# Attention stage: the window value product of the previous block spread over three units, with its result passes moved later

A Trainium2 kernel in raw Bass, reviewed for correctness before it was run.

## The reference

~~~python
import jax, jax.numpy as jnp
from jax import lax
import numpy as np
D_MODEL = 2048
BATCH = 1
SEQ = 1024
DEPTH = 1
MEM_LEN = 256
MIX_WIDTH = D_MODEL
A_WIDTH = MIX_WIDTH // 2
A_HEAD_DIM = 128
A_HEADS = A_WIDTH // A_HEAD_DIM
CONV_K = 5
CHUNK = 64
B_WIDTH = MIX_WIDTH // 4
B_HEAD_DIM = 64
B_Q_HEADS = B_WIDTH // B_HEAD_DIM
B_KV_HEADS = B_Q_HEADS // 4
WINDOW = 128
C_WIDTH = MIX_WIDTH // 4
C_HEADS = 4
C_HEAD_DIM = C_WIDTH // C_HEADS
ROPE_THETA = 10000.0
EPS = 1e-6
IN_SIZES = (A_WIDTH, A_WIDTH, A_WIDTH, A_WIDTH, A_HEADS, A_HEADS, A_HEADS, A_HEADS,
            B_WIDTH, B_KV_HEADS * B_HEAD_DIM, B_KV_HEADS * B_HEAD_DIM, B_WIDTH,
            C_WIDTH, C_WIDTH)
IN_WIDTH = sum(IN_SIZES)
kernel_name = "hybrid_deltanet_swa_sink_memxattn_layer"
F32 = jnp.float32
def rms_norm(t, w):
    tf = t.astype(F32)
    y = tf * lax.rsqrt(jnp.mean(tf * tf, axis=-1, keepdims=True) + EPS)
    return (y * w.astype(F32)).astype(t.dtype)
def l2_norm(t):
    tf = t.astype(F32)
    return tf * lax.rsqrt(jnp.sum(tf * tf, axis=-1, keepdims=True) + EPS)
def rope(t):
    seq, d = t.shape[1], t.shape[-1]
    inv = ROPE_THETA ** (-jnp.arange(0, d, 2, dtype=F32) / d)
    ang = jnp.arange(seq, dtype=F32)[:, None] * inv[None, :]
    cos = jnp.cos(ang)[None, :, None, :]
    sin = jnp.sin(ang)[None, :, None, :]
    tf = t.astype(F32)
    t1, t2 = tf[..., : d // 2], tf[..., d // 2:]
    return jnp.concatenate([t1 * cos - t2 * sin, t2 * cos + t1 * sin], axis=-1).astype(t.dtype)
def centred_depthwise_conv(t, w):
    c = t.shape[-1]
    pad = CONV_K // 2
    return lax.conv_general_dilated(
        t, w.astype(t.dtype)[:, None, :], window_strides=(1,), padding=[(pad, pad)],
        dimension_numbers=("NWC", "WIO", "NWC"), feature_group_count=c)
def gated_delta_rule_chunked(q, k, v, g, beta):
    bsz, seq, nh, dk = q.shape
    dv = v.shape[-1]
    n = seq // CHUNK
    def to_chunks(t):
        t = t.astype(F32).reshape((bsz, n, CHUNK, nh) + t.shape[3:])
        return jnp.moveaxis(t, 3, 1)
    q = to_chunks(q) * (dk ** -0.5)
    k, v, g, beta = to_chunks(k), to_chunks(v), to_chunks(g), to_chunks(beta)
    gc = jnp.cumsum(g, axis=-1)
    idx = jnp.arange(CHUNK)
    incl = idx[:, None] >= idx[None, :]
    strict = idx[:, None] > idx[None, :]
    diff = gc[..., :, None] - gc[..., None, :]
    decay = jnp.where(incl, jnp.exp(jnp.where(incl, diff, 0.0)), 0.0)
    kb = k * beta[..., None]
    vb = v * beta[..., None]
    a = -jnp.where(strict, jnp.einsum('bhncd,bhnkd->bhnck', kb, k) * decay, 0.0)
    def fwd_sub(i, tm):
        row = tm[..., i, :]
        return tm.at[..., i, :].set(row + jnp.einsum('...j,...jk->...k', row, tm))
    tinv = lax.fori_loop(1, CHUNK, fwd_sub, a) + jnp.eye(CHUNK, dtype=F32)
    u = jnp.einsum('bhnck,bhnkd->bhncd', tinv, vb)
    w = jnp.einsum('bhnck,bhnkd->bhncd', tinv, kb * jnp.exp(gc)[..., None])
    qk = jnp.einsum('bhncd,bhnkd->bhnck', q, k) * decay
    q_dec = q * jnp.exp(gc)[..., None]
    k_dec = k * jnp.exp(gc[..., -1:] - gc)[..., None]
    chunk_decay = jnp.exp(gc[..., -1])
    xs = tuple(jnp.moveaxis(t_, 2, 0) for t_ in (u, w, qk, q_dec, k_dec, chunk_decay))
    def step(state, xs_i):
        u_i, w_i, qk_i, qd_i, kd_i, cd_i = xs_i
        v_new = u_i - jnp.einsum('bhcd,bhde->bhce', w_i, state)
        o = (jnp.einsum('bhcd,bhde->bhce', qd_i, state)
             + jnp.einsum('bhck,bhke->bhce', qk_i, v_new))
        state = state * cd_i[..., None, None] + jnp.einsum('bhcd,bhce->bhde', kd_i, v_new)
        return state, o
    s0 = jnp.zeros((bsz, nh, dk, dv), F32)
    _, o = lax.scan(step, s0, xs)
    return jnp.transpose(o, (1, 0, 3, 2, 4)).reshape(bsz, seq, nh, dv)
def windowed_gqa_with_sink(q, k, v, sink):
    bsz, seq, hq, d = q.shape
    hkv = k.shape[2]
    grp = hq // hkv
    nb = seq // WINDOW
    qb = q.reshape(bsz, nb, WINDOW, hkv, grp, d)
    def band(t):
        tp = jnp.pad(t, ((0, 0), (WINDOW, WINDOW), (0, 0), (0, 0)))
        tp = tp.reshape(bsz, nb + 2, WINDOW, hkv, d)
        return jnp.concatenate([tp[:, :-2], tp[:, 1:-1], tp[:, 2:]], axis=2)
    kw, vw = band(k), band(v)
    s = jnp.einsum('bnqhgd,bnkhd->bnhgqk', qb, kw).astype(F32) * (d ** -0.5)
    i = jnp.arange(WINDOW)
    j = jnp.arange(3 * WINDOW)
    blk = jnp.arange(nb)
    rel = j[None, :] - WINDOW - i[:, None]
    kpos = blk[:, None] * WINDOW - WINDOW + j[None, :]
    mask = (jnp.abs(rel) <= WINDOW)[None] & ((kpos >= 0) & (kpos < seq))[:, None, :]
    mask = mask[None, :, None, None]
    s = jnp.where(mask, s, -jnp.inf)
    sink_l = sink.astype(F32).reshape(1, 1, hkv, grp, 1, 1)
    m = jnp.maximum(jnp.max(s, axis=-1, keepdims=True), sink_l)
    p = jnp.exp(s - m)
    p = p / (jnp.sum(p, axis=-1, keepdims=True) + jnp.exp(sink_l - m))
    o = jnp.einsum('bnhgqk,bnkhd->bnqhgd', p.astype(v.dtype), vw)
    return o.reshape(bsz, seq, hq, d)
def memory_cross_attention(q, k, v):
    d = q.shape[-1]
    s = jnp.einsum('bshd,bmhd->bhsm', q, k).astype(F32) * (d ** -0.5)
    p = jax.nn.softmax(s, axis=-1)
    return jnp.einsum('bhsm,bmhd->bshd', p.astype(v.dtype), v)
def hybrid_layer(h, mem, norm_w, w_in, conv_w_a, a_log_fwd, a_log_bwd, dt_bias_fwd,
                 dt_bias_bwd, o_norm_a, q_norm_b, k_norm_b, sink_b, mem_norm_w, w_mem_kv,
                 q_norm_c, k_norm_c, w_out):
    bsz, seq, _ = h.shape
    hn = rms_norm(h, norm_w)
    proj = hn @ w_in.astype(hn.dtype)
    (qa, ka, va, za, alpha_f, alpha_b, beta_f, beta_b,
     qb, kb, vb, zb, qc, zc) = jnp.split(proj, np.cumsum(IN_SIZES)[:-1].tolist(), axis=-1)
    qkv = jax.nn.silu(centred_depthwise_conv(jnp.concatenate([qa, ka, va], axis=-1), conv_w_a))
    qa, ka, va = jnp.split(qkv, 3, axis=-1)
    qa = l2_norm(qa.reshape(bsz, seq, A_HEADS, A_HEAD_DIM))
    ka = l2_norm(ka.reshape(bsz, seq, A_HEADS, A_HEAD_DIM))
    va = va.reshape(bsz, seq, A_HEADS, A_HEAD_DIM).astype(F32)
    g_f = -jnp.exp(a_log_fwd.astype(F32)) * jax.nn.softplus(alpha_f.astype(F32) + dt_bias_fwd.astype(F32))
    g_b = -jnp.exp(a_log_bwd.astype(F32)) * jax.nn.softplus(alpha_b.astype(F32) + dt_bias_bwd.astype(F32))
    bt_f = jax.nn.sigmoid(beta_f.astype(F32))
    bt_b = jax.nn.sigmoid(beta_b.astype(F32))
    flip = lambda t: jnp.flip(t, axis=1)
    o_fwd = gated_delta_rule_chunked(qa, ka, va, g_f, bt_f)
    o_bwd = flip(gated_delta_rule_chunked(flip(qa), flip(ka), flip(va), flip(g_b), flip(bt_b)))
    o_a = rms_norm((o_fwd + o_bwd).astype(h.dtype), o_norm_a).reshape(bsz, seq, A_WIDTH)
    o_a = o_a * jax.nn.silu(za)
    qb = rope(rms_norm(qb.reshape(bsz, seq, B_Q_HEADS, B_HEAD_DIM), q_norm_b))
    kb = rope(rms_norm(kb.reshape(bsz, seq, B_KV_HEADS, B_HEAD_DIM), k_norm_b))
    vb = vb.reshape(bsz, seq, B_KV_HEADS, B_HEAD_DIM)
    o_b = windowed_gqa_with_sink(qb, kb, vb, sink_b).reshape(bsz, seq, B_WIDTH)
    o_b = o_b * jax.nn.silu(zb)
    mn = rms_norm(mem, mem_norm_w)
    kv_m = mn @ w_mem_kv.astype(mn.dtype)
    km, vm = jnp.split(kv_m, 2, axis=-1)
    mlen = mem.shape[1]
    km = rms_norm(km.reshape(bsz, mlen, C_HEADS, C_HEAD_DIM), k_norm_c)
    vm = vm.reshape(bsz, mlen, C_HEADS, C_HEAD_DIM)
    qc = rms_norm(qc.reshape(bsz, seq, C_HEADS, C_HEAD_DIM), q_norm_c)
    o_c = memory_cross_attention(qc, km, vm).reshape(bsz, seq, C_WIDTH)
    o_c = o_c * jax.nn.silu(zc)
    mixed = jnp.concatenate([o_a.astype(h.dtype), o_b.astype(h.dtype), o_c.astype(h.dtype)], axis=-1)
    return h + mixed @ w_out.astype(h.dtype)
def setup_inputs(seed: int = 0) -> dict:
    key = jax.random.key(seed)
    ks = jax.random.split(key, 20)
    nrm = lambda k_, shape: jax.random.normal(k_, shape, F32)
    x = nrm(ks[0], (BATCH, SEQ, D_MODEL))
    mem = nrm(ks[1], (BATCH, MEM_LEN, D_MODEL))
    norm_w = 1.0 + 0.02 * nrm(ks[2], (DEPTH, D_MODEL))
    w_in = nrm(ks[3], (DEPTH, D_MODEL, IN_WIDTH)) * D_MODEL ** -0.5
    conv_w_a = nrm(ks[4], (DEPTH, CONV_K, 3 * A_WIDTH)) * CONV_K ** -0.5
    a_log_fwd = jnp.log(jax.random.uniform(ks[5], (DEPTH, A_HEADS), F32, 1.0, 16.0))
    a_log_bwd = jnp.log(jax.random.uniform(ks[6], (DEPTH, A_HEADS), F32, 1.0, 16.0))
    dt_f = jnp.exp(jax.random.uniform(ks[7], (DEPTH, A_HEADS), F32, jnp.log(1e-3), jnp.log(1e-1)))
    dt_b = jnp.exp(jax.random.uniform(ks[8], (DEPTH, A_HEADS), F32, jnp.log(1e-3), jnp.log(1e-1)))
    dt_bias_fwd = dt_f + jnp.log(-jnp.expm1(-dt_f))
    dt_bias_bwd = dt_b + jnp.log(-jnp.expm1(-dt_b))
    o_norm_a = 1.0 + 0.02 * nrm(ks[9], (DEPTH, A_HEAD_DIM))
    q_norm_b = 1.0 + 0.02 * nrm(ks[10], (DEPTH, B_HEAD_DIM))
    k_norm_b = 1.0 + 0.02 * nrm(ks[11], (DEPTH, B_HEAD_DIM))
    sink_b = 0.5 * nrm(ks[12], (DEPTH, B_Q_HEADS))
    mem_norm_w = 1.0 + 0.02 * nrm(ks[13], (DEPTH, D_MODEL))
    w_mem_kv = nrm(ks[14], (DEPTH, D_MODEL, 2 * C_WIDTH)) * D_MODEL ** -0.5
    q_norm_c = 1.0 + 0.02 * nrm(ks[15], (DEPTH, C_HEAD_DIM))
    k_norm_c = 1.0 + 0.02 * nrm(ks[16], (DEPTH, C_HEAD_DIM))
    w_out = nrm(ks[17], (DEPTH, MIX_WIDTH, D_MODEL)) * MIX_WIDTH ** -0.5
    return {"x": x, "mem": mem, "norm_w": norm_w, "w_in": w_in, "conv_w_a": conv_w_a,
            "a_log_fwd": a_log_fwd, "a_log_bwd": a_log_bwd, "dt_bias_fwd": dt_bias_fwd,
            "dt_bias_bwd": dt_bias_bwd, "o_norm_a": o_norm_a, "q_norm_b": q_norm_b,
            "k_norm_b": k_norm_b, "sink_b": sink_b, "mem_norm_w": mem_norm_w,
            "w_mem_kv": w_mem_kv, "q_norm_c": q_norm_c, "k_norm_c": k_norm_c, "w_out": w_out}
def reference(x, mem, norm_w, w_in, conv_w_a, a_log_fwd, a_log_bwd, dt_bias_fwd, dt_bias_bwd,
              o_norm_a, q_norm_b, k_norm_b, sink_b, mem_norm_w, w_mem_kv, q_norm_c, k_norm_c,
              w_out):
    h = x
    for l in range(DEPTH):
        h = hybrid_layer(h, mem, norm_w[l], w_in[l], conv_w_a[l], a_log_fwd[l], a_log_bwd[l],
                         dt_bias_fwd[l], dt_bias_bwd[l], o_norm_a[l], q_norm_b[l], k_norm_b[l],
                         sink_b[l], mem_norm_w[l], w_mem_kv[l], q_norm_c[l], k_norm_c[l], w_out[l])
    return h
_drawn_inputs = setup_inputs
def setup_inputs(seed=0):
    import zlib
    import numpy as np
    out = dict(_drawn_inputs(seed))
    spreads = {}
    factors = {'norm_w': 4.548,
     'o_norm_a': 22.56,
     'q_norm_b': 22.415,
     'k_norm_b': 23.25,
     'sink_b': 8.0,
     'mem_norm_w': 8.0,
     'q_norm_c': 8.0,
     'k_norm_c': 8.0}
    for name, (base, spread) in spreads.items():
        noise = np.random.default_rng([zlib.crc32(name.encode()), seed]).standard_normal(out[name].shape)
        drawn = base * np.exp(spread * noise) if base else spread * noise
        out[name] = __import__('jax').numpy.asarray(drawn.astype(out[name].dtype))
    for name, factor in factors.items():
        out[name] = (out[name] * factor).astype(out[name].dtype)
    return out
~~~

## The kernel before

This version passed the check below.

Parts that the change does not touch are left out, as marked.

~~~python
from contextlib import ExitStack
import math
import numpy as np
import concourse.bass as bass
from concourse import mybir
ALU = mybir.AluOpType
ACT = mybir.ActivationFunctionType
AX_X = mybir.AxisListType.X
F32 = mybir.dt.float32
F32R = mybir.dt.float32r
P = 128
D_MODEL, SEQ, MEM_LEN = 2048, 1024, 256
KT = D_MODEL // P
HALF = 512
NH = SEQ // HALF
A_HEADS, CONV_K, PAD = 8, 5, 2
CHUNK = 128
NC = SEQ // CHUNK
B_HEADS, B_DIM, WINDOW = 8, 64, 128
C_HEADS = 4
EPS = 1e-6
NEG = -1e30
T_A = 0
T_BQ = 4 * A_HEADS
T_BK = T_BQ + 4
T_BV = T_BK + 1
T_BZ = T_BV + 1
T_CZ = T_BZ + 4
T_GATE = T_CZ + 4
T_CQ = T_GATE + 1
TILES = T_CQ + 4
LEVELS = (2, 4, 8, 16, 32, 64)
class Names:
# ... lines 34 to 36 left out
    def sb(self, name, shape, dt=F32):
        return self.stack.enter_context(self.nc.sbuf_tensor(self.prefix + name, shape, dt))
# ... lines 39 to 42 left out
    def ps(self, name, shape, dt=F32):
        return self.stack.enter_context(self.nc.psum_tensor(self.prefix + name, shape, dt))
    def sem(self, name):
        self.sems.append(self.nc.alloc_semaphore(name=self.prefix + name))
# ... lines 47 to 51 left out
def front_stage(nc, c, args, x_hi, x_lo, proj, kv_scratch, gate_rows, cols, stored):
    UNIT = KT // 2
    MEM_TILES, MEM_UNITS, MEM_PIECES = 8, 16, 4
    PIECES = MEM_PIECES + KT
    SLOTS = 3
    LATE = 12
    FIRST = 3
    EARLY_UNITS = MEM_UNITS + 2 * FIRST
    SK = 3
    RU = 2
    REST = (KT - 2 * SK) // RU
    PU = 2 * REST
    RING = REST
    PAIRS = (TILES - FIRST) // 2
    KINDS = ("cz",) + ("cc", "cz") * (A_HEADS - 1) + ("pp",) * 3 + ("zz",) * 4 + ("gp", "pp")
    GATE_T = T_GATE + 1
    CZ_BEFORE = 4 * A_HEADS
    with ExitStack() as stack:
        n = Names(nc, stack, "pr_")
        SW, RW = SK * P, RU * P
# ... lines 72 to 91 left out
        LOW, HIGH = slice(0, P // 2), slice(P // 2, P)
        early_cols = [slice(b * UNIT * P, (b + 1) * UNIT * P) for b in (3, 0, 1, 2)]
        S_AT = wide - 7 * SW
# ... lines 95 to 287 left out
        def _(pe):
# ... lines 289 to 329 left out
            def block_product(out, a, b, first, last_):
                for j in range(SK):
                    w = slice(a.start + j * P, a.start + (j + 1) * P)
                    hi, lo = b[j]
                    for i, (l, r) in enumerate(((w_lo, hi), (w_hi, lo), (w_hi, hi))):
                        last = pe.matmul(out, l[:, w], r, start=first and j == 0 and i == 0,
                                         stop=last_ and j == SK - 1 and i == 2, skip_group_check=True)
                return last
            def rest_product(out, u, h, first, last_):
                for k in range(RU):
                    w = slice(rest_cols[u].start + k * P, rest_cols[u].start + (k + 1) * P)
                    kk = 2 * SK + RU * (u % REST) + k
                    for i, (l, r) in enumerate(((w_lo, x_hi), (w_hi, x_lo), (w_hi, x_hi))):
                        last = pe.matmul(out, l[:, w], r[:, kk, tok[h]], start=first and k == 0 and i == 0,
                                         stop=last_ and k == RU - 1 and i == 2, skip_group_check=True)
                return last
            def rest_ready(p, u):
# ... lines 347 to 777 left out
def delta_stage(nc, c, proj, gate_rows, cols, args, mixed, stored, kv_scratch, early):
    NT = 2 * NC
    with ExitStack() as stack:
# ... lines 781 to 783 left out
        dec, root = n.sb("dec", [P, NT, P]), n.sb("root", [P, 2, SEQ])
        k_rows, v_rows = n.sb("k_rows", [P, NC, P]), n.sb("v_rows", [P, 2, NC, P])
        neg_all, egc = (n.sb(x, [P, 2, A_HEADS, NC]) for x in ("neg_all", "egc"))
        negc, kdc = (n.sb(x, [P, 2, NC]) for x in ("negc", "kdc"))
# ... lines 788 to 795 left out
        onorm = n.sb("onorm", [P, 1])
        ring, pp, po = n.ps("ring", [P, 4, HALF]), n.ps("pp", [P, 2, HALF]), n.ps("po", [P, 2, HALF])
        masks, neg, one_level, ident = c["masks"], c["neg"], c["level1"], c["ident"]
        l_k, l_q, l_v, l_g, l_z, l_on, l_neg, l_mask = (n.sem(x) for x in ("l_k", "l_q", "l_v", "l_g", "l_z", "l_on", "l_neg", "l_mask"))
# ... lines 800 to 820 left out
        Q_SCALE = P * math.sqrt(EPS)
        L = len(LEVELS)
        LT, LZ = 4 * (L - 1), 4 * L
        KS = 2 * (NC - 1)
# ... lines 825 to 923 left out
        def _(act):
# ... lines 925 to 961 left out
            def value_rows(g, parity, bank):
# ... lines 963 to 965 left out
                for half in range(2):
                    act.wait_ge(e_tr, g * 4 + (half + 3))
                    for i in range(4):
                        chunk = 4 * half + i
                        last = act.activation(v_rows[:, parity, chunk], bank[:, half, bass.ts(i, P)], ACT.Copy,
                                              scale=vscale[:, chunk:chunk + 1])
                    last.then_inc(e_rows, 1)
            def end_squares(f):
# ... lines 974 to 976 left out
                for half in range(2):
                    act.activation(osq[:, bass.ts(half, HALF)], po[:, half], ACT.Square).then_inc(f_sq, 1)
            def end_roots(f):
                for half in range(2):
# ... lines 981 to 985 left out
            def end_take(f):
# ... lines 987 to 989 left out
                for half in range(2):
                    act.activation(fin[:, bass.ts(half, HALF)], po[:, half], ACT.Copy,
                                   scale=onorm[:, 0:1]).then_inc(f_x, 1)
            def take_t(h):
# ... lines 994 to 1073 left out
            act.activation(egc[:], cols[:, 0:2], ACT.Exp).then_inc(e_eg_all, 1)
            key_rows(0, 0, po)
            key_logs(0)
            value_scales(0)
# ... lines 1078 to 1179 left out
        def _(dve):
# ... lines 1181 to 1308 left out
            for half in range(2):
                cols_ = bass.ts(half, HALF)
                dve.scalar_tensor_tensor(fin[:, cols_], po[:, half], onorm[:, 0:1], z[:, parity, cols_],
                                         ALU.mult, ALU.mult).then_inc(f_x, 1)
            dve.wait_ge(f_x, f * 2 + 2)
# ... lines 1314 to 1316 left out
        def _(pe):
# ... lines 1318 to 1389 left out
            def scan_step(h, parity, t):
# ... lines 1391 to 1398 left out
                for direction in range(2):
                    tile = direction * NC + chunk_of(direction, t)
                    out = ring[:, t % 2, bass.ts(direction, P)]
                    last = pe.matmul(out, dt[:, parity, tile], v_rows[:, parity, chunk_of(direction, t)],
                                     start=direction == 0, stop=False,
                                     skip_group_check=True)
                if t > 0:
                    pe.wait_ge(s_sd, h * KS + 2 * t)
                    for direction in range(2):
                        tile = direction * NC + chunk_of(direction, t)
                        last = pe.matmul(ring[:, t % 2, bass.ts(direction, P)], wt[:, tile], state[:, t % 2, direction],
                                         start=False, stop=direction == 1, skip_group_check=True)
                last.then_inc(s_vn, 1)
                if t > 0:
                    for direction in range(2):
                        chunk = chunk_of(direction, t)
                        pe.matmul(po[:, chunk // 4, bass.ts(chunk % 4, P)], state[:, t % 2, direction],
                                  qd[:, parity, direction * NC + chunk], start=False, stop=False, skip_group_check=True)
                pe.wait_ge(s_vd, h * NC + (t + 1))
                if t < NC - 1:
# ... lines 1419 to 1423 left out
                for direction in range(2):
                    chunk = chunk_of(direction, t)
                    last = pe.matmul(po[:, chunk // 4, bass.ts(chunk % 4, P)], vnew[:, t % 2, direction],
                                     pt[:, parity, direction * NC + chunk], start=t == 0, stop=t == NC - 1,
                                     skip_group_check=True)
                last.then_inc(s_o, 1)
            def early_sums(i):
# ... lines 1431 to 1495 left out
            for half in range(2):
                for i in range(4):
                    last = pe.transpose(po[:, half, bass.ts(i, P)], qk[:, 1, bass.ts(4 * half + i, P)], ident[:])
                last.then_inc(e_tr, 1)
            for half in range(2):
# ... lines 1501 to 1522 left out
def attention_stage(nc, c, proj, early, mixed, stored, w_out, first):
    BLK, W = SEQ // P, 3 * P
    U = 5
    LAST = U - 1
    with ExitStack() as stack:
# ... lines 1528 to 1530 left out
        rot_q, qcos, v_in, nsink = (n.sb("rot_q", [P, P]), n.sb("qcos", [P, SEQ]), n.sb("v_in", [P, SEQ]),
                                    n.sb("nsink", [P, 2, 4]))
        v_rows = n.sb("v_rows", [P, BLK + 2, P])
        mem_v = n.sb("mem_v", [P, 2, HALF])
        mem_k = kvt[:, 4:8]
# ... lines 1536 to 1539 left out
        mx, negm, rsum, diff, sinks = (n.sb(x, [P, 2, 4]) for x in ("mx", "negm", "rsum", "diff", "sinks"))
        pt_b, pt_c = n.sb("pt_b", [P, 2, 3, 2, 4, P]), n.sb("pt_c", [P, 2, C_HEADS, P])
        out_b, out_c = n.sb("out_b", [P, 4, P]), n.sb("out_c", [P, 4, P])
        ps = n.ps("ps", [P, 2, 2, HALF])
        tp, po, px = n.ps("tp", [P, 2, HALF]), n.ps("po", [P, HALF]), n.ps("px", [P, HALF])
        l_v, l_q, l_z = (n.sem(x) for x in ("l_v", "l_q", "l_z"))
        p_zero, p_w = n.sem("p_zero"), n.sem("p_w")
        k_v, k_vd, k_mt, k_mk = (n.sem(x) for x in ("k_v", "k_vd", "k_mt", "k_mk"))
        b_rot, b_q, b_mem = (n.sem(x) for x in ("b_rot", "b_q", "b_mem"))
        b_s, b_a, b_m, b_n, b_e, b_es, b_d, b_p = (
            n.sem(x) for x in ("b_s", "b_a", "b_m", "b_n", "b_e", "b_es", "b_d", "b_p"))
        b_t, b_td, b_o, b_res = (n.sem(x) for x in ("b_t", "b_td", "b_o", "b_res"))
        st_b, st_c = n.sem("st_b"), n.sem("st_c")
        m_raw, w_raw = n.sb("m_raw", [P, 4, SEQ]), n.sb("w_raw", [P, 4, HALF])
        o_m, o_w, o_mh, o_ml, o_wh, o_wl = (n.sem(x) for x in ("o_m", "o_w", "o_mh", "o_ml", "o_wh", "o_wl"))
        block = stack.enter_context(nc.Block())
        AHEAD = 2
        LOWEST = -3e38
        def blocks(slot):
            for h in range(BLK):
                slot(h, h % 2, h < BLK - 1, 0 if h == 0 else 2 if h == BLK - 1 else 1)
        def after(h, k):
            return h >= k
        def proj_block(first, h):
            return proj[first:first + 4, :, bass.ds(h * P, P)].rearrange("a p n -> p a n")
        @block.sync
        def _(sp):
            sp.dma_start(v_in[:], proj[T_BV]).then_inc(l_v, 16)
            def load_queries(h, parity):
                if after(h, 2):
                    sp.wait_ge(l_q, h * 32 - 32)
                    sp.wait_ge(b_q, h * 3 - 3)
# ... lines 1572 to 1574 left out
            def load_gates(h, parity):
                if after(h, 1):
                    sp.wait_ge(l_z, h * 32)
                if after(h, 2):
                    sp.wait_ge(b_res, h * 2 - 2)
                sp.dma_start(z_in[:, parity, 0:4], proj_block(T_BZ, h)).then_inc(l_z, 16)
                sp.dma_start(z_in[:, parity, 4:8], proj_block(T_CZ, h)).then_inc(l_z, 16)
# ... lines 1582 to 1588 left out
            def store(h):
                sp.wait_ge(b_res, h * 2 + 1)
                sp.dma_start(mixed[A_HEADS:A_HEADS + 4, :, bass.ds(h * P, P)].rearrange("a p n -> p a n"),
                             out_b[:]).then_inc(st_b, 16)
                sp.wait_ge(b_res, h * 2 + 2)
                sp.dma_start(mixed[A_HEADS + 4:A_HEADS + 8, :, bass.ds(h * P, P)].rearrange("a p n -> p a n"),
                             out_c[:]).then_inc(st_c, 16)
            def slot(h, parity, more, w):
                if h + 2 < BLK:
                    load_queries(h + 2, parity)
                if more:
# ... lines 1600 to 1604 left out
            blocks(slot)
            rows = slice((BLK - 1) * P, BLK * P)
            sp.wait_ge(st_b, 16 * BLK - 16)
            sp.wait_ge(st_c, 16 * BLK - 16)
            sp.wait_ge(b_res, BLK * 2 - 1)
            sp.dma_start(mixed[A_HEADS:A_HEADS + 4, :, rows].rearrange("a p n -> p a n"), out_b[:]).then_inc(stored, 16)
            sp.wait_ge(b_res, BLK * 2)
            sp.dma_start(mixed[A_HEADS + 4:A_HEADS + 8, :, rows].rearrange("a p n -> p a n"), out_c[:]).then_inc(stored, 16)
        @block.gpsimd
        def _(pool):
            pool.memset(v_rows[:, 0], 0.0).then_inc(p_zero, 1)
            pool.memset(v_rows[:, BLK + 1], 0.0).then_inc(p_zero, 1)
        @block.scalar
        def _(act):
# ... lines 1619 to 1621 left out
            for half in range(2):
                act.wait_ge(k_v, half + 1)
                act.activation(v_rows[:, 1 + 4 * half:5 + 4 * half], tp[:, half].rearrange("p (a n) -> p a n", n=P),
                               ACT.Copy).then_inc(k_vd, 1)
            def exps(h, u, odd, parity):
# ... lines 1627 to 1642 left out
            def take_t(h, u):
                if u == 0 and after(h, 2):
                    act.wait_ge(b_o, h * 2 - 3)
                if u == LAST and after(h, 1):
                    act.wait_ge(b_o, h * 2)
                for i in range(2):
                    act.wait_ge(b_t, h * 10 + (2 * u + i + 1))
                    if u < LAST:
                        act.activation(pt_b[:, h % 2, :, i, u], tp[:, i, 0:W].rearrange("p (a n) -> p a n", n=P),
                                       ACT.Copy).then_inc(b_td, 1)
                    else:
                        act.activation(pt_c[:, i], tp[:, i].rearrange("p (a n) -> p a n", n=P),
                                       ACT.Copy).then_inc(b_td, 1)
            def slot(h, parity, more, w):
                for u in range(U):
# ... lines 1658 to 1660 left out
                        exps(h + 1, 0, (parity + U) % 2, 1 - parity)
                    take_t(h, u)
                    if h == 5 and u < 4:
                        act.wait_ge(o_m, 64)
                        act.activation(first["m_hi"][:, u], m_raw[:, u], ACT.Copy).then_inc(o_mh, 1)
                    if h == 6 and u == 0:
                        act.wait_ge(o_w, 16)
                        act.activation(first["w_hi"][:], w_raw[:], ACT.Copy).then_inc(o_wh, 1)
            exps(0, 0, 0, 0)
            blocks(slot)
        @block.vector
        def _(dve):
            dve.tensor_scalar(rot_q[:], rot[:], qw[:, 0:1], None, ALU.mult).then_inc(p_w, 1)
            dve.tensor_scalar(qcos[:], cos[:], qw[:, 0:1], None, ALU.mult).then_inc(p_w, 1)
            dve.tensor_scalar(nsink[:], early["sink"][:], -1.0, None, ALU.mult).then_inc(p_w, 1)
            dve.wait_ge(p_w, 3)
            def queries_scaled(h, parity):
                if after(h, 1):
                    dve.wait_ge(l_q, h * 32)
                    dve.wait_ge(b_q, h * 3)
                if after(h, 2):
                    dve.wait_ge(b_s, h * U - U)
                at = bass.ds(h * P, P)
                dve.tensor_tensor(q_rope[:, parity], q_in[:, parity, 0:4],
                                  qcos[:, None, at].to_broadcast([P, 4, P]), ALU.mult).then_inc(b_q, 1)
                dve.tensor_scalar(q_mem[:, parity], q_in[:, parity, 4:8], cw_[:, 0:1], None, ALU.mult).then_inc(b_mem, 1)
            def queries_rotated(h):
                at = bass.ds(h * P, P)
                dve.wait_ge(b_rot, h + 1)
                dve.tensor_tensor(q_tmp[:], px[:].rearrange("p (a n) -> p a n", n=P),
                                  sin[:, None, at].to_broadcast([P, 4, P]), ALU.mult).then_inc(b_q, 1)
            def queries_added(h, parity):
                dve.wait_ge(b_q, h * 3 + 2)
                dve.tensor_tensor(q_rope[:, parity], q_rope[:, parity], q_tmp[:], ALU.add).then_inc(b_q, 1)
            def maxima(h, u, odd, which):
                dve.wait_ge(b_s, h * U + (u + 1))
                if not (h == 0 and u < 2):
                    dve.wait_ge(b_e, h * 12 + (-4, 0, 2, 4, 6)[u])
                    dve.wait_ge(b_es, h * 4 + (0, 0, 1, 2, 3)[u])
                if u < LAST:
                    for i in range(2):
                        dve.tensor_tensor_reduce(sm[:, odd, i], ps[:, odd, i, 0:W], window[:, which],
                                                 rq[:, h, 2 * u + i:2 * u + i + 1], LOWEST, ALU.add, ALU.max,
                                                 mx[:, odd, i:i + 1]).then_inc(b_a, 1)
                    dve.wait_ge(b_a, h * 8 + (2 * u + 2))
                    dve.scalar_tensor_tensor(negm[:, odd, 0:2], mx[:, odd, 0:2], -1.0, nsink[:, :, u],
                                             ALU.mult, ALU.min).then_inc(b_n, 1)
                    dve.wait_ge(b_n, h * 9 + (2 * u + 1))
                    dve.tensor_tensor(diff[:, odd, 0:2], negm[:, odd, 0:2], nsink[:, :, u], ALU.subtract).then_inc(b_n, 1)
                else:
                    dve.tensor_reduce(mx[:, odd].rearrange("p (b a) -> p b a", b=2), ps[:, odd].rearrange("p b (a n) -> p b a n", n=MEM_LEN),
                                      AX_X, ALU.max).then_inc(b_m, 1)
                    dve.wait_ge(b_m, h * 2 + 1)
                    dve.tensor_scalar(mx[:, odd], mx[:, odd], -1.0, None, ALU.mult).then_inc(b_m, 1)
                    dve.wait_ge(b_m, h * 2 + 2)
                    dve.tensor_tensor(negm[:, odd], mx[:, odd], rq[:, bass.ds(h, 1), 8:12].rearrange("p a t -> p (a t)"),
                                      ALU.mult).then_inc(b_n, 1)
            def probabilities(h, u, odd):
                if u < LAST:
                    dve.wait_ge(b_e, h * 12 + (2 * u + 2))
                    dve.wait_ge(b_es, h * 4 + (u + 1))
                    dve.tensor_tensor(rsum[:, odd, 0:2], rsum[:, odd, 0:2], sinks[:, odd, 0:2], ALU.add).then_inc(b_d, 1)
                    dve.wait_ge(b_d, h * 9 + (2 * u + 1))
                    dve.reciprocal(rsum[:, odd, 0:2], rsum[:, odd, 0:2]).then_inc(b_d, 1)
                    dve.wait_ge(b_d, h * 9 + (2 * u + 2))
                    for i in range(2):
                        part = prob[:, odd, i * W:i * W + W]
                        dve.tensor_scalar(part, part, rsum[:, odd, i:i + 1], None, ALU.mult).then_inc(b_p, 1)
                else:
                    dve.wait_ge(b_e, h * 12 + 12)
                    dve.reciprocal(rsum[:, odd], rsum[:, odd]).then_inc(b_d, 1)
                    dve.wait_ge(b_d, h * 9 + 9)
                    for i in range(4):
                        part = prob[:, odd, i * MEM_LEN:(i + 1) * MEM_LEN]
                        dve.tensor_scalar(part, part, rsum[:, odd, i:i + 1], None, ALU.mult).then_inc(b_p, 1)
            def results(h, parity, which):
                out, st = ((out_b, st_b), (out_c, st_c))[which]
                dve.wait_ge(b_o, h * 2 + (which + 1))
                dve.wait_ge(l_z, h * 32 + 32)
                if after(h, 1):
                    dve.wait_ge(st, h * 16)
                dve.scalar_tensor_tensor(out[:], (po, px)[which][:].rearrange("p (a n) -> p a n", n=P), 0.5,
                                         z_in[:, parity, 4 * which:4 * which + 4], ALU.mult, ALU.mult).then_inc(b_res, 1)
            def slot(h, parity, more, w):
                for u in range(U):
                    if u < LAST:
                        maxima(h, u + 1, (parity + u + 1) % 2, w)
                    elif more:
                        maxima(h + 1, 0, (parity + U) % 2, NEXT_WINDOW(h))
                    probabilities(h, u, (parity + u) % 2)
                    if h > 0 and u == 1:
                        results(h - 1, 1 - parity, 0)
                    if more and u == 0:
                        queries_scaled(h + 1, 1 - parity)
                    if more and u == 1:
                        queries_rotated(h + 1)
                    if more and u == 2:
                        queries_added(h + 1, 1 - parity)
                    if h > 0 and u == 3:
                        results(h - 1, 1 - parity, 1)
            def NEXT_WINDOW(h):
                return 2 if h == BLK - 2 else 1
            queries_scaled(0, 0)
            queries_rotated(0)
            queries_added(0, 0)
            maxima(0, 0, 0, 0)
            blocks(slot)
            for f in range(4):
                dve.wait_ge(o_mh, f + 1)
                dve.tensor_tensor(first["m_lo"][:, f], m_raw[:, f],
                                  first["m_hi"][:, f].bitcast(F32), ALU.subtract).then_inc(o_ml, 1)
            results(BLK - 1, 1, 0)
            results(BLK - 1, 1, 1)
            dve.wait_ge(o_wh, 1)
            dve.tensor_tensor(first["w_lo"][:], w_raw[:], first["w_hi"][:].bitcast(F32),
                              ALU.subtract).then_inc(o_wl, 1)
        @block.tensor
        def _(pe):
            def memory_rows():
                for m in range(2):
                    for i in range(C_HEADS):
                        last = pe.transpose(ps[:, 1, m, bass.ts(i, P)], kvt[:, i, bass.ts(m, P)], c["ident"][:])
                    last.then_inc(k_mt, 1)
            def value_rows():
                for half in range(2):
                    pe.wait_ge(l_v, 16)
                    for i in range(4):
                        last = pe.transpose(tp[:, half, bass.ts(i, P)], v_in[:, bass.ts(4 * half + i, P)], c["ident"][:])
                    last.then_inc(k_v, 1)
            def rotate(h, parity):
                if after(h, 1):
                    pe.wait_ge(l_q, h * 32)
                    pe.wait_ge(b_q, h * 3)
                if after(h, 3):
                    pe.wait_ge(b_res, h * 2 - 4)
                pe.matmul(px[:], rot_q[:], q_in[:, parity, 0:4].rearrange("p a n -> p (a n)"),
                          start=True, stop=True).then_inc(b_rot, 1)
            def scores(h, u, odd, parity):
                if not (h == 0 and u < 2):
                    if u in (1,):
                        pe.wait_ge(b_e, h * 12)
                    else:
                        pe.wait_ge(b_a, h * 8 + {0: 0, 2: 2, 3: 4, 4: 6}[u])
                if u < LAST:
                    if u == 0:
                        pe.wait_ge(b_q, h * 3 + 3)
                    for g in range(2):
                        rows = slice(64 * g, 64 * g + 64)
                        last = pe.matmul(ps[:, odd, g, 0:W], q_rope[rows, parity, u], k_pad[rows, bass.ds(h * P, W)],
                                         start=True, stop=True)
                else:
                    pe.wait_ge(b_mem, h + 1)
                    for i in range(C_HEADS):
                        last = pe.matmul(ps[:, odd, i // 2, bass.ts(i % 2, MEM_LEN)], q_mem[:, parity, i], mem_k[:, i],
                                         start=True, stop=True)
                last.then_inc(b_s, 1)
            def transposes(h, u, odd):
                for i in range(2):
                    if u < LAST:
                        pe.wait_ge(b_p, h * 12 + (2 * u + i + 1))
                    else:
                        pe.wait_ge(b_p, h * 12 + 12)
                    if not (h == 0 and u == 0):
                        pe.wait_ge(b_td, h * 10 + (2 * u + i - 1))
                    if u < LAST:
                        for kc in range(3):
                            last = pe.transpose(tp[:, i, bass.ts(kc, P)], prob[:, odd, i * W + kc * P:i * W + (kc + 1) * P],
                                                c["ident"][:])
                    else:
                        for head in range(C_HEADS):
                            at = head * MEM_LEN + i * P
                            last = pe.transpose(tp[:, i, bass.ts(head, P)], prob[:, odd, at:at + P], c["ident"][:])
                    last.then_inc(b_t, 1)
            def window_values(h):
                pe.wait_ge(b_td, h * 10 + 8)
                if after(h, 1):
                    pe.wait_ge(b_res, h * 2 - 1)
                for kc in range(3):
                    for g in range(2):
                        last = pe.matmul(po[64 * g:64 * g + 64, :], v_rows[:, h + kc, 64 * g:64 * g + 64],
                                         pt_b[:, h % 2, kc, g].rearrange("p a n -> p (a n)"), start=kc == 0, stop=kc == 2)
                last.then_inc(b_o, 1)
            def memory_values(h):
                pe.wait_ge(b_td, h * 10 + 10)
                pe.wait_ge(b_q, min(h * 3 + 8, 3 * BLK))
                for head in range(C_HEADS):
                    for m in range(2):
                        last = pe.matmul(px[:, bass.ts(head, P)], mem_v[:, m, bass.ts(head, P)], pt_c[:, m, head],
                                         start=m == 0, stop=m == 1)
                last.then_inc(b_o, 1)
            def slot(h, parity, more, w):
                for u in range(U):
                    if u + AHEAD < U:
                        scores(h, u + AHEAD, (parity + u) % 2, parity)
                    elif more:
                        scores(h + 1, u + AHEAD - U, (parity + u) % 2, 1 - parity)
                    transposes(h, u, (parity + u) % 2)
                    if more and u == 0:
                        rotate(h + 1, 1 - parity)
                    if h > 0 and u == 0:
                        window_values(h - 1)
                    if h > 0 and u == 2:
                        memory_values(h - 1)
            memory_rows()
            pe.wait_ge(p_w, 3)
            rotate(0, 0)
            scores(0, 0, 0, 0)
            pe.wait_ge(k_mk, 2)
            scores(0, 1, 1, 0)
            value_rows()
            pe.wait_ge(k_vd, 2)
            pe.wait_ge(p_zero, 2)
            blocks(slot)
            window_values(BLK - 1)
            memory_values(BLK - 1)
def output_stage(nc, c, mixed, w_out, x, out, early, first, stored):
    FT, QUART = D_MODEL // P, 4
    NQ, NS, GROUP = FT // QUART, D_MODEL // HALF, 4
    with ExitStack() as stack:
        n = Names(nc, stack, "ou_")
        hi_rest, lo_rest = n.sb("hi_rest", [P, FT - QUART, SEQ], F32R), n.sb("lo_rest", [P, FT - QUART, SEQ], F32R)
        m_hi = [first["m_hi"][:, f] if f < QUART else hi_rest[:, f - QUART] for f in range(FT)]
        m_lo = [first["m_lo"][:, f] if f < QUART else lo_rest[:, f - QUART] for f in range(FT)]
        w_hi, w_lo = ([first[x_][:], n.sb(x_, [P, QUART, HALF], F32R)[:]] for x_ in ("w_hi", "w_lo"))
        w_raw = [part.rearrange("p (a n) -> p a n", n=HALF) for part in
                 (early["pair"][:].rearrange("p a n -> p (a n)"), early["more"][:, 0:2 * SEQ])]
        res = early["kvt"][:].rearrange("p a n -> p (a n)").rearrange("p (a n) -> p a n", n=HALF)
        x_in = early["q_in"][:].rearrange("p a b n -> p (a b n)").rearrange("p (a n) -> p a n", n=HALF)
        m_raw = [part for buf in (res, x_in) for part in
                 (buf[:, 0:2].rearrange("p a n -> p (a n)"), buf[:, 2:4].rearrange("p a n -> p (a n)"))]
        acc = n.ps("acc", [P, 2, GROUP, HALF])
        l_m = [n.sem(f"l_m{i}") for i in range(4)]
        l_w = [n.sem(f"l_w{i}") for i in range(2)]
        m_h, m_l, w_h, w_l, used, acc_done, left, l_x, o_r = (
            n.sem(x_) for x_ in ("m_h", "m_l", "w_h", "w_l", "used", "acc_done", "left", "l_x", "o_r"))
        st = n.sem("st")
        block = stack.enter_context(nc.Block())
        ONE = 1
        KU = NQ - 1
        @block.sync
        def _(sp):
            def tokens(q):
                for f in range(QUART * q, QUART * q + QUART):
                    if f >= 2 * QUART:
                        sp.wait_ge(m_l, f - 3)
                    sp.dma_start(m_raw[f % 4], mixed[f]).then_inc(l_m[f % 4], 16)
            def load(sl, q, wait):
                wait()
                sp.dma_start(w_raw[q % 2], w_out[bass.ds(sl, 1), :, QUART * HALF * q:QUART * HALF * (q + 1)]
                             .rearrange("a p (q n) -> p (a q) n", n=HALF)).then_inc(l_w[q % 2], 16)
            def step(i, g, first):
                for q in range(NQ):
                    if first:
                        if q == 0:
                            continue
                        if q == 1:
                            load(i, q, lambda: None)
                        tokens(q)
                        if q == 1:
                            continue
                    load(i, q, lambda:
                         sp.wait_ge(w_l, i * (2 * NQ) + (g * NQ + q - 1)))
                if first:
                    sp.wait_ge(m_l, FT)
                else:
                    sp.wait_ge(o_r, i * (2 * GROUP) + g * GROUP)
                sp.dma_start(x_in[:], x[GROUP * P * g:GROUP * P * (g + 1), bass.ds(i * HALF, HALF)]
                             .rearrange("(a p) n -> p a n", p=P)).then_inc(l_x, 16)
            sp.wait_ge(stored, 64)
            step(0, 0, True)
            step(0, 1, False)
            with sp.Fori(1, NS) as i:
                step(i, 0, False)
                step(i, 1, False)
        @block.scalar
        def _(act):
            def high(i, g, q):
                act.wait_ge(l_w[q % 2], i * (16 * NQ) + 16 * (g * (NQ // 2) + q // 2 + 1))
                if q == 1:
                    act.wait_ge(acc_done, i * (2 * GROUP) + (g * GROUP + ONE))
                else:
                    act.wait_ge(used, i * (2 * KU) + (g * KU + max(q - 1, 0) + ONE))
                act.activation(w_hi[q % 2], w_raw[q % 2], ACT.Copy).then_inc(w_h, 1)
            for q in range(1, NQ):
                if q == 1:
                    high(0, 0, q)
                for f in range(QUART * q, QUART * q + QUART):
                    act.wait_ge(l_m[f % 4], 16 * (f // 4))
                    act.activation(m_hi[f], m_raw[f % 4], ACT.Copy).then_inc(m_h, 1)
                if q > 1:
                    high(0, 0, q)
            for q in range(NQ):
                high(0, 1, q)
            with act.Fori(1, NS) as i:
                for g in range(2):
                    for q in range(NQ):
                        high(i, g, q)
        @block.gpsimd
        def _(pool):
            with pool.Fori(0, NS) as i:
                for g in range(2):
                    pool.wait_ge(o_r, i * (2 * GROUP) + (g + 1) * GROUP)
                    pool.dma_start(out[GROUP * P * g:GROUP * P * (g + 1), bass.ds(i * HALF, HALF)]
                                   .rearrange("(a p) n -> p a n", p=P), res[:]).then_inc(st, 16)
# ... lines 1965 to 2035 left out
def program(nc, args, out):
    proj = nc.dram_tensor("proj_scratch", (TILES, P, SEQ), F32, kind=args.get("kind", "Internal")).ap()
    kv_scratch = nc.dram_tensor("kv_scratch", (P, 8, MEM_LEN), F32, kind="Internal").ap()
    gate_rows = nc.dram_tensor("gate_rows", (2, A_HEADS, SEQ), F32, kind="Internal").ap()
    mixed = nc.dram_tensor("mixed_scratch", (D_MODEL // P, P, SEQ), F32, kind=args.get("kind", "Internal")).ap()
    with ExitStack() as stack:
# ... lines 2042 to 2057 left out
        with ExitStack() as held:
            x_hi = held.enter_context(nc.sbuf_tensor("x_hi", [P, KT, SEQ], F32R))
            x_lo = held.enter_context(nc.sbuf_tensor("x_lo", [P, KT, SEQ], F32R))
# ... lines 2061 to 2064 left out
        BLK = SEQ // P
        early = {name: n.sb("e_" + name, shape) for name, shape in (
            ("pair", [P, 2, SEQ]), ("more", [P, 2 * SEQ + 2 * P]), ("rq", [P, BLK, 12]),
            ("window", [P, 3, 3 * P]), ("kvt", [P, 8, MEM_LEN]), ("q_in", [P, 2, 8, P]), ("qw", [P, 1]), ("kw", [P, 1]),
            ("cw", [P, 1]), ("sink", [P, 2, 4]), ("rot", [P, P]), ("half_ones", [P, 2]), ("pair_ones", [P, P]))}
# ... lines 2070 to 2072 left out
        QUART = 4
# ... lines 2074 to 2109 left out
def lay_out(x, mem, norm_w, w_in, conv_w_a, a_log_fwd, a_log_bwd, dt_bias_fwd, dt_bias_bwd, o_norm_a, q_norm_b,
            k_norm_b, sink_b, mem_norm_w, w_mem_kv, q_norm_c, k_norm_c, w_out):
    A, B = A_HEADS * P, B_HEADS * B_DIM
# ... lines 2113 to 2150 left out
def kernel(**inputs):
# ... lines 2152 to 2155 left out
    args = {k: nc.dram_tensor("in_" + k, a.shape, mybir.dt.from_np(a.dtype), kind="ExternalInput").ap()
            for k, a in arrays.items()}
    out = nc.dram_tensor("out", (SEQ, D_MODEL), F32, kind="ExternalOutput").ap()
# ... lines 2159 to 2162 left out
~~~

## The change

The window value product of block h - 1 used to run as one burst of six wide matmuls in unit 0 of slot h. It now issues one pair of matmuls per key block in units 0, 1 and 2, so that the score matmuls and transposes the other engines wait for are not held behind the burst. The memory value product moves from unit 2 to unit 3, and the two vector passes that scale and gate the results move to units 3 and 4, so that the vector engine does not wait on products not yet issued.

~~~diff
--- before.py
+++ after.py
@@ -1747,17 +1747,17 @@
                         maxima(h, u + 1, (parity + u + 1) % 2, w)
                     elif more:
                         maxima(h + 1, 0, (parity + U) % 2, NEXT_WINDOW(h))
                     probabilities(h, u, (parity + u) % 2)
-                    if h > 0 and u == 1:
+                    if h > 0 and u == 3:
                         results(h - 1, 1 - parity, 0)
                     if more and u == 0:
                         queries_scaled(h + 1, 1 - parity)
                     if more and u == 1:
                         queries_rotated(h + 1)
                     if more and u == 2:
                         queries_added(h + 1, 1 - parity)
-                    if h > 0 and u == 3:
+                    if h > 0 and u == 4:
                         results(h - 1, 1 - parity, 1)
             def NEXT_WINDOW(h):
                 return 2 if h == BLK - 2 else 1
             queries_scaled(0, 0)
@@ -1830,17 +1830,19 @@
                         for head in range(C_HEADS):
                             at = head * MEM_LEN + i * P
                             last = pe.transpose(tp[:, i, bass.ts(head, P)], prob[:, odd, at:at + P], c["ident"][:])
                     last.then_inc(b_t, 1)
-            def window_values(h):
-                pe.wait_ge(b_td, h * 10 + 8)
-                if after(h, 1):
-                    pe.wait_ge(b_res, h * 2 - 1)
-                for kc in range(3):
-                    for g in range(2):
-                        last = pe.matmul(po[64 * g:64 * g + 64, :], v_rows[:, h + kc, 64 * g:64 * g + 64],
-                                         pt_b[:, h % 2, kc, g].rearrange("p a n -> p (a n)"), start=kc == 0, stop=kc == 2)
-                last.then_inc(b_o, 1)
+            def window_values(h, kc):
+                if kc == 0:
+                    pe.wait_ge(b_td, h * 10 + 8)
+                    if after(h, 1):
+                        pe.wait_ge(b_res, h * 2 - 1)
+                for g in range(2):
+                    last = pe.matmul(po[64 * g:64 * g + 64, :], v_rows[:, h + kc, 64 * g:64 * g + 64],
+                                     pt_b[:, h % 2, kc, g].rearrange("p a n -> p (a n)"), start=kc == 0, stop=kc == 2,
+                                     skip_group_check=True)
+                if kc == 2:
+                    last.then_inc(b_o, 1)
             def memory_values(h):
                 pe.wait_ge(b_td, h * 10 + 10)
                 pe.wait_ge(b_q, min(h * 3 + 8, 3 * BLK))
                 for head in range(C_HEADS):
@@ -1856,11 +1858,11 @@
                         scores(h + 1, u + AHEAD - U, (parity + u) % 2, 1 - parity)
                     transposes(h, u, (parity + u) % 2)
                     if more and u == 0:
                         rotate(h + 1, 1 - parity)
-                    if h > 0 and u == 0:
-                        window_values(h - 1)
-                    if h > 0 and u == 2:
+                    if h > 0 and u < 3:
+                        window_values(h - 1, u)
+                    if h > 0 and u == 3:
                         memory_values(h - 1)
             memory_rows()
             pe.wait_ge(p_w, 3)
             rotate(0, 0)
@@ -1870,9 +1872,10 @@
             value_rows()
             pe.wait_ge(k_vd, 2)
             pe.wait_ge(p_zero, 2)
             blocks(slot)
-            window_values(BLK - 1)
+            for kc in range(3):
+                window_values(BLK - 1, kc)
             memory_values(BLK - 1)
 def output_stage(nc, c, mixed, w_out, x, out, early, first, stored):
     FT, QUART = D_MODEL // P, 4
     NQ, NS, GROUP = FT // QUART, D_MODEL // HALF, 4
~~~

## The check

The check is the build for the chip, then a run in the instruction-level simulator with its race detector on. The run must end, and the outputs must be finite and agree with the reference within bounds. The ways it can end:

A. it passes
B. a data race: two accesses to the same memory (SBUF, PSUM or DRAM) that nothing orders, a PSUM bank conflict among them
C. a semaphore race: a wait that different increments can meet, or an increment or clear that is not ordered with a wait and can change what the wait sees
D. deadlock or hang: instructions wait on each other for ever, whether the build finds the cycle, the simulator stops, or the run times out
E. NaN or inf turns up in an output or on the way
F. wrong values: finite, but they differ from the reference by more than the check allows
G. a read of memory that was never written or still holds another tile's data, or an access out of bounds
H. the build refuses the kernel: no space, an operand or instruction that the hardware rules do not allow, or a check of the builder such as low-precision accumulation
I. the chip stops the program with an error

## The review, before the run

**PSUM group in `po`.** `po` is `[P, HALF]` fp32, exactly one bank. `ps` takes four banks, `tp` two, `po` and `px` one each, eight in all. The scores and transposes that now run between the pieces go to other banks, so no foreign `start` clears the written-bits of `po`. The two `g` halves cover partitions 0-63 and 64-127, which are disjoint quadrants. `start=kc == 0`, `stop=kc == 2` and `skip_group_check=True` suit an interleaved group. Safe.

**`po` reuse.** `window_values(h, 0)` waits for `b_res` 2h-1, which is `results(h-1, 0)`. Pieces 1 and 2 follow on the same engine. Safe.

**`pt_b` and `pt_c`.** `take_t(h, 0)` waits for `b_o` 2h-3, the last piece of block h-2, since only `kc == 2` increments. `take_t(h, LAST)` waits for `b_o` 2h, which is `memory_values(h-1)`, issued in unit 3 before `transposes(h, 4)`. Safe.

**Counts.** `b_o` still gains two per block, window before memory. `b_res` gains two per block, in the same order. The tail calls all three pieces. Totals are unchanged.

**Deadlock.** In slot h the vector engine waits in unit 3 for the piece PE issues in unit 2, and in unit 4 for the product PE issues in unit 3. `memory_values(h-1)` needs `b_q` 3h+5, which is `queries_rotated(h+1)` from unit 1. `rotate(h+2)` in slot h+1 needs `b_res` 2h, produced in slot h, unit 4. `load_gates(h+1)` and `store(h-1)` need at most `b_res` 2h. No cycle.

**`z_in`, `out_b`, `out_c`.** The guards `b_res` 2h-2, `l_z` and `st` count completions, so moving the passes does not loosen them.

**`px`.** This bank deserves the least trust. It is shared by `rotate` and `memory_values`, and read by `queries_rotated` and `results(., 1)`. `memory_values(h)` has no `b_res` wait of its own. It waits only for `b_td` 10h+10 and `b_q` min(3h+8, 24). That it comes after `results(h-1, 1)`, which reads `px`, has to come from elsewhere:

- For h up to 5, `rotate(h+2)` waits for `b_res` 2h, and `memory_values(h)` follows it. Ordered.
- For h = 6 there is no `rotate(8)`. `results(5, 1)` now sits in slot 6, unit 4. PE's `transposes(7, 0)` waits for `b_p` from `probabilities(7, 0)`, a later vector instruction. Ordered.
- For h = 7, `results(6, 1)` used to stand in slot 7, unit 3, ahead of `probabilities(7, 4)`. The wait `pe.wait_ge(b_p, h * 12 + 12)` = 96 in `transposes(7, 4)` therefore covered it. It now stands in unit 4, after `probabilities(7, 4)`, so `b_p` 96 is reached before it runs.

What PE waits for after that is:

- `b_td` 77 and 78 in the transposes;
- `b_td` 78 and `b_res` 7*2-1 = 13 in `window_values(7, 0)`;
- `b_td` 80 and `b_q` 24 in `memory_values(7)`.

`b_res` 13 is `results(6, 0)`; `results(6, 1)` is 14. `b_td` 80 comes from ScalarE's `take_t(7, 4)`, which waits for `b_o` 14 and `b_t`, both PE increments. `b_q` 24 was reached in slot 6. None of these follows the read in `results(6, 1)`.

So `memory_values(7)` may write `px` with `start=m == 0` while VectorE still reads block 6's result from it. The two touch the same bank and quadrants with nothing between them. The Trainium skill's PSUM page calls for a semaphore guard by bank and quadrant here. In practice the transposes, two ScalarE copies and six window matmuls probably let the read finish first, so the values would likely be right. A race detector that follows ordering should still report it.

**Numerics, shapes, reads.** The accumulation order over `kc` is the same, the slices are the same, and every operand is written before use.

Chances: A 5%, B 89%, C 2%, D 2%, E 0%, F 1%, G 0%, H 1%, I 0%.

Forecast: B

## The result

The version failed with a data race.

~~~text
PsumBankConflict: PSUM bank conflict (core 0): PE WRITE(at_px) and the earlier DVE READ(at_px) both use PSUM bank 7, partitions 0-31, and nothing orders them: the earlier instruction is DVE instruction #2141 and engine PE is only synchronized with DVE instructions through #2140. Two engines may not access one 2048-byte PSUM bank within the same 32-partition quadrant at the same time, reads included and whether or not their bytes overlap (here partitions 0-127 on DVE and 0-127 on PE): the bank is one single-ported RAM per partition and the hardware does not arbitrate. On trn2 the NEFF runs to completion and NRT reports TRAINIUM_NC_ERROR_TYPE_PSUM_COLLISION (NRT_EXEC_COMPLETED_WITH_ERR, code 1004), a colliding read can return corrupted data and a colliding Activation or DVE write is mostly dropped; measured for every pairing of a PE write, an Activation read or write and a DVE read or write in one block, clean across quadrants and across banks. Order the two with a semaphore wait, or put them on different banks. (neuron-cc's scheduler fences such pairs, in a pass concourse does not run; Tile serializes the accesses to each PSUM bank.)
Prior Instruction I-11231 : DVE TensorScalarPtr wait:S[at_st_c]>=96 out=[dt.float32@at_out_c_set:[[512, 128], [1, 512]]] in=[dt.float32@at_px_set:[[512, 128], [1, 512]], 0.5, dt.float32@at_z_in_set+512:[[2048, 128], [1, 512]]] op0=AluOpType.mult reverse0=False op1=AluOpType.mult reverse1=False apply_transpose=False is_tensor_scalar_addr=False is_scalar_tensor_tensor=True is_tensor_tensor_scan=False negate_second_output=False  update:S[at_b_res]++1
Current Instruction I-12000 :  PE Matmult wait:S[at_b_q]>=24 out=[dt.float32@at_px_set:[[512, 128], [1, 128]]] in=[dt.float32@at_pt_c_set:[[1024, 128], [1, 128]], dt.float32@at_mem_v_set:[[1024, 128], [1, 128]]] start_tensor_calc=True stop_tensor_calc=False tile_size=(128, 128) tile_position=(0, 0) 
~~~

## The repair

A later version passed the same check. Against the failing version:

~~~diff
--- before.py
+++ after.py
@@ -1839,18 +1839,20 @@
                 for g in range(2):
                     last = pe.matmul(po[64 * g:64 * g + 64, :], v_rows[:, h + kc, 64 * g:64 * g + 64],
                                      pt_b[:, h % 2, kc, g].rearrange("p a n -> p (a n)"), start=kc == 0, stop=kc == 2,
                                      skip_group_check=True)
                 if kc == 2:
                     last.then_inc(b_o, 1)
             def memory_values(h):
                 pe.wait_ge(b_td, h * 10 + 10)
                 pe.wait_ge(b_q, min(h * 3 + 8, 3 * BLK))
+                if after(h, 1):
+                    pe.wait_ge(b_res, h * 2)
                 for head in range(C_HEADS):
                     for m in range(2):
                         last = pe.matmul(px[:, bass.ts(head, P)], mem_v[:, m, bass.ts(head, P)], pt_c[:, m, head],
                                          start=m == 0, stop=m == 1)
                 last.then_inc(b_o, 1)
             def slot(h, parity, more, w):
                 for u in range(U):
                     if u + AHEAD < U:
                         scores(h, u + AHEAD, (parity + u) % 2, parity)
~~~

## Why

The two instructions in the message are `results(6, 1)` on the vector engine and the first matmul of `memory_values(7)` on PE.

- `results(h, 1)` waits with `dve.wait_ge(st, h * 16)`. The printed `wait:S[at_st_c]>=96` gives h = 6. It reads `px` and increments `b_res`, as the printed line does.
- The matmul waits on `b_q` >= 24. `min(h * 3 + 8, 3 * BLK)` is 24 only for h = 6 or 7. `results(6, 1)` itself waits for `b_o` 14, which `memory_values(6)` raises. A write to `px` after that read is therefore h = 7. `start_tensor_calc=True` and the unshifted `px` output fit head 0, m = 0.

`px` holds 512 fp32 per partition, one whole bank, so unordered accesses to it by two engines conflict in every quadrant that both touch. The message names partitions 0-31, and both accesses cover 0-127.

`memory_values` never waited on `b_res`. Its order after the previous block's read was borrowed from other waits.

Before the change, `results(6, 1)` stood in slot 7 at u == 3, ahead of `probabilities(7, 4)`. The last `b_p` increment of that pass is number 7 * 12 + 12 = 96. PE waits for 96 in `transposes(7, 4)` before the tail, so the read was covered.

The line `if h > 0 and u == 4:` put `results(6, 1)` after `probabilities(7, 4)` in the vector engine's order. Reaching `b_p` 96 now says nothing about it.

PE's remaining waits before the write do not cover it either:

- `b_res` 13 in `window_values(7, 0)` is `results(6, 0)`, one increment short.
- `b_td` 80 comes from ScalarE, whose waits in `take_t(7, 4)` are on PE's `b_o` and `b_t`.
- `b_q` 24 is `queries_added(7)`, done in slot 6.

This agrees with the message, where PE is synchronized through #2140 and the read is #2141. In code order, the last compute instruction before the read is the final scaling of `probabilities(7, 4)`. What the tool counts as an instruction is not shown.

Earlier trips stay ordered. For h from 1 to 5, `rotate(h + 2)` waits for `b_res` 2h in the same PE slot, before `memory_values(h)`. For h = 6, the `b_p` waits of slot 7 follow `results(5, 1)`. Only the tail lost its cover, because no rotation waits there for `b_res` 14 and no softmax pass follows `results(6, 1)`.

The repair adds two lines to `memory_values`:

`if after(h, 1):`
`pe.wait_ge(b_res, h * 2)`

Each block adds two to `b_res`, window before memory, so 2h is reached exactly when `results(h - 1, 1)` completes. For h = 7 that is 14, the read in the message. This is a cure: the write really waits for the read. For h from 1 to 6 the wait adds no new order, because 2h has already been covered. It makes no cycle, since `results(6, 1)` needs `b_o` 14, the gates of block 6, the stores up to block 5 and the vector instructions before it, none of which depends on `memory_values(7)`.

The repair leaves alone the split of `window_values` into three pieces, the `skip_group_check=True`, and the moves of the passes. The later version passed with all of them, so none of them is a fault once that wait is there. Moving `results(h - 1, 0)` to u == 3 and `memory_values(h - 1)` to u == 3 is likewise harmless here.

The run stopped at this conflict, so it does not show whether any output would have been wrong. Keeping `results(., 1)` ahead of `probabilities(., 4)` might also have restored the order; that is not run.

## On a chip

It could do harm if the read and the matmul overlap in time: the Trainium skill's PSUM page says the hardware does not arbitrate, the run ends with status 1004, and a colliding read mostly returns wrong data. Here that would spoil block 6's memory attention result. Nothing shown says whether the two would overlap on a chip.

## The review in hindsight

The review was right, down to the pair of instructions. The deciding step was to ask what orders `memory_values(h)` after `results(h-1, 1)` separately for h up to 5, h = 6 and h = 7. It noticed that the pass "now stands in unit 4, after `probabilities(7, 4)`, so `b_p` 96 is reached before it runs", and then went through every remaining PE wait with its number.

One remark is weaker than the rest: that the copies and matmuls "probably let the read finish first". `results(6, 1)` also waits for a store through `dve.wait_ge(st, h * 16)` and for `l_z`, so its start is not bounded by the compute work that the review counted. The remark was hedged and did not sway the forecast.

## What to carry to other kernels

When an instruction moves past another on its engine, the increments it has moved past stop vouching for it; list the waits on other engines that relied on that order. Check the last trip and the code after the loop separately, because waits carried by the next trip's work are missing there. Where a PSUM bank is written again, prefer a direct wait on its last reader's own semaphore to an order borrowed from another chain.
